# A change to a kernel

A Trainium2 kernel in Tile. Each change is traced through the code before it is run; then its result is given, and at the end why.

## The inputs

From the reference program:

~~~python
D_MODEL = 1024
BATCH = 1
SEQ = 512
DEPTH = 1
CHUNK = 64
D_PLE = 256
D_FF = 2816
D_CONV = 512
CONV_WIDTH = 31
N_HEADS_GLA = 4
D_GLA_K = 256
D_GLA_V = 512
HEAD_K = D_GLA_K // N_HEADS_GLA
HEAD_V = D_GLA_V // N_HEADS_GLA
GATE_RANK = 16
GATE_TAU = 16.0
D_MIX = D_CONV + D_GLA_V
D_IN = 2 * D_CONV + 2 * D_GLA_K + 2 * D_GLA_V + GATE_RANK
EPS = 1e-6
SPLIT_POINTS = (
    D_CONV,
    2 * D_CONV,
    2 * D_CONV + D_GLA_K,
    2 * D_CONV + 2 * D_GLA_K,
    2 * D_CONV + 2 * D_GLA_K + D_GLA_V,
    2 * D_CONV + 2 * D_GLA_K + 2 * D_GLA_V,
)
kernel_name = "hymba_conformer_gla_macaron_block"
_drawn_inputs = setup_inputs
def setup_inputs(seed: int = 0) -> dict:
    key = jax.random.key(seed)
    ks = jax.random.split(key, 24)
    f32 = jnp.float32
    def w(k, shape, fan_in):
        return jax.random.normal(k, shape, f32) * (fan_in ** -0.5)
    def gain(k, shape):
        return 1.0 + 0.05 * jax.random.normal(k, shape, f32)
    def bias(k, shape, scale=0.02):
        return scale * jax.random.normal(k, shape, f32)
    return {
        "x": jax.random.normal(ks[0], (BATCH, SEQ, D_MODEL), f32),
        "p": jax.random.normal(ks[1], (DEPTH, BATCH, SEQ, D_PLE), f32),
        "ffn1_norm": gain(ks[2], (DEPTH, D_MODEL)),
        "ffn1_w_in": w(ks[3], (DEPTH, D_MODEL, 2 * D_FF), D_MODEL),
        "ffn1_w_out": w(ks[4], (DEPTH, D_FF, D_MODEL), D_FF),
        "mix_norm": gain(ks[5], (DEPTH, D_MODEL)),
        "w_in": w(ks[6], (DEPTH, D_MODEL, D_IN), D_MODEL),
        "conv_w": w(ks[7], (DEPTH, CONV_WIDTH, D_CONV), CONV_WIDTH),
        "conv_b": bias(ks[8], (DEPTH, D_CONV)),
        "conv_ln_g": gain(ks[9], (DEPTH, D_CONV)),
        "conv_ln_b": bias(ks[10], (DEPTH, D_CONV)),
        "gate_w_up": w(ks[11], (DEPTH, GATE_RANK, D_GLA_K), GATE_RANK),
        "gate_b": bias(ks[12], (DEPTH, D_GLA_K), 0.1),
        "gla_norm": gain(ks[13], (DEPTH, D_GLA_V)),
        "w_out": w(ks[14], (DEPTH, D_MIX, D_MODEL), D_MIX),
        "ffn2_norm": gain(ks[15], (DEPTH, D_MODEL)),
        "ffn2_w_in": w(ks[16], (DEPTH, D_MODEL, 2 * D_FF), D_MODEL),
        "ffn2_w_out": w(ks[17], (DEPTH, D_FF, D_MODEL), D_FF),
        "ple_norm": gain(ks[18], (DEPTH, D_MODEL)),
        "ple_w_gate": w(ks[19], (DEPTH, D_MODEL, D_MODEL), D_MODEL),
        "ple_w_proj": w(ks[20], (DEPTH, D_PLE, D_MODEL), D_PLE),
        "final_norm": gain(ks[21], (D_MODEL,)),
    }
def setup_inputs(seed=0):
    import zlib
    import numpy as np
    out = dict(_drawn_inputs(seed))
    spreads = {}
    factors = {'conv_b': 4.328,
     'conv_ln_g': 2.813,
     'conv_ln_b': 7.918,
     'gate_b': 4.252,
     'gla_norm': 3.4,
     'ffn2_norm': 3.552,
     'ple_norm': 7.471}
    for name, (base, spread) in spreads.items():
        noise = np.random.default_rng([zlib.crc32(name.encode()), seed]).standard_normal(out[name].shape)
        drawn = base * np.exp(spread * noise) if base else spread * noise
        out[name] = __import__('jax').numpy.asarray(drawn.astype(out[name].dtype))
    for name, factor in factors.items():
        out[name] = (out[name] * factor).astype(out[name].dtype)
    return out
~~~

## The kernel

This version passes the check below.

~~~python
from contextlib import ExitStack
import concourse.bass as bass
import concourse.tile as tile
from concourse import mybir
from concourse.masks import make_identity
from concourse._compat import with_exitstack
F32 = mybir.dt.float32
F32R = mybir.dt.float32r
I32 = mybir.dt.int32
AF = mybir.ActivationFunctionType
ALU = mybir.AluOpType
PSUM = bass.MemoryType.PSUM
P = 128
SEQ = 512
D = 1024
DC = D // P
DFF = 2816
D_CONV = 512
WIDTH = 31
PAD = WIDTH - 1
HK = 64
HV = 128
CH = 64
NCH = SEQ // CH
TB = SEQ // P
RANK = 16
D_PLE = 256
EPS = 1e-6
FFN1_CUTS = ((0, 8), (8, 16), (16, 22))
FFN2_CUTS = ((0, 12), (12, 22))
class Ordered:
    def __init__(self, tc, engine):
        self.tc, self.engine, self.on, self.last = tc, engine, False, None
    def __getattr__(self, name):
        call = getattr(self.engine, name)
        def run(*args, **kwargs):
            inst = call(*args, **kwargs)
            if self.on:
                if self.last is not None:
                    self.behind(inst, self.last)
                self.last = inst
            return inst
        return run
    def behind(self, inst, first):
        self.tc.add_manual_dep(inst.ins, first.ins.name,
                               mybir.DependencyInfo(mybir.DependencyClass.NoSync, mybir.DependencyReason.DATA),
                               reason="order")
@with_exitstack
def block_kernel(ctx: ExitStack, tc: tile.TileContext, a: dict, out: bass.AP):
    nc = tc.nc
    pe, dve, act = (Ordered(tc, e) for e in (nc.tensor, nc.vector, nc.scalar))
    pool = nc.gpsimd
    def in_order(on):
        for e in (pe, dve, act):
            e.on, e.last = on, None
    cp = ctx.enter_context(tc.tile_pool(name="const", bufs=1))
    big = ctx.enter_context(tc.tile_pool(name="big", bufs=1))
    wp = ctx.enter_context(tc.tile_pool(name="w", bufs=1))
    tp = ctx.enter_context(tc.tile_pool(name="tmp", bufs=2))
    pp = ctx.enter_context(tc.tile_pool(name="ps", bufs=8, space=PSUM))
    uid = [0]
    def nm(s):
        uid[0] += 1
        return f"{s}_{uid[0]}"
    NA = 41
    NCV = 4
    def bt(dt=F32, s="a"):
        return big.tile([P, SEQ], dt, tag="A", bufs=NA, name=nm(s))
    def cvt(dt=F32, s="cv"):
        return big.tile([P, SEQ], dt, tag="CV", bufs=NCV, name=nm(s))
    def tmp(s, w=SEQ, dt=F32, bufs=2):
        return tp.tile([P, w], dt, tag=s, bufs=bufs, name=nm(s))
    def bank():
        return pp.tile([P, SEQ], F32, tag="mm", bufs=7, name=nm("ps"))
    def aux():
        return pp.tile([P, SEQ], F32, tag="aux", bufs=1, name=nm("ax"))
    ident = cp.tile([P, P], F32, name="ident")
    make_identity(nc, ident)
    ones = cp.tile([P, 1], F32, name="ones")
    pool.memset(ones, 1.0)
    negh = cp.tile([P, 16], F32, name="negh")
    pool.memset(negh, -0.5)
    vecs = [("ffn1_norm", 8), ("mix_norm", 8), ("ffn2_norm", 8), ("ple_norm", 8),
            ("conv_b", 4), ("conv_ln_g", 4), ("conv_ln_b", 4), ("gate_b", 2), ("gla_norm", 4)]
    nrow = sum(n for _, n in vecs) - 8
    vcols = {}
    def columns(names, n, tile_name, queue):
        row = cp.tile([n, P], F32, name=tile_name + "r")
        col = cp.tile([P, n], F32, name=tile_name)
        r0 = 0
        for name, m in names:
            queue.dma_start(out=row[r0:r0 + m, :], in_=a[name][0].rearrange("(r p) -> r p", p=P))
            for c in range(m):
                vcols[name, c] = col[:, r0 + c:r0 + c + 1]
            r0 += m
        ps = bank()
        pe.transpose(ps[:, 0:n], row, ident[:n, :n])
        return dve.tensor_copy(col, ps[:, 0:n])
    def vec(name, c):
        return vcols[name, c]
    warm = cp.tile([P, 1], F32, name="warm")
    act.copy(warm, ones)
    in_order(True)
    columns(vecs[:1], 8, "vcol1", nc.sync)
    xt = [[None, None] for _ in range(TB)]
    def load_x(e):
        for t in range(TB):
            xt[t][e] = bt(s="x")
            nc.sync.dma_start(out=xt[t][e], in_=a["x"][0, t * P:(t + 1) * P, e * SEQ:(e + 1) * SEQ])
    def split(src, s, alloc=bt):
        hi, lo = alloc(F32R, s + "H"), alloc(F32R, s + "L")
        h_, l_ = hi, lo
        if len(src.shape) == 3:
            h_, l_ = (t.rearrange("p (k c) -> p k c", k=src.shape[1]) for t in (hi, lo))
        act.copy(h_, src)
        dve.tensor_tensor(out=l_, in0=src, in1=h_.bitcast(F32), op=ALU.subtract)
        return hi, lo
    def gsplit(src, g, s):
        hi = bt(F32R, s + "H")
        act.activation(hi, src, AF.Copy, scale=g)
        lo = bt(F32R, s + "L")
        dve.scalar_tensor_tensor(out=lo, in0=src, scalar=g, in1=hi.bitcast(F32),
                                 op0=ALU.mult, op1=ALU.subtract)
        return hi, lo
    def load(src, k0, nk, c0, ncol):
        raw = wp.tile([P, 2048], F32, tag="raw", bufs=2, name=nm("wr"))
        r3 = raw[:, :nk * ncol].rearrange("p (k c) -> p k c", k=nk)
        nc.sync.dma_start(out=r3, in_=src[k0 * P:(k0 + nk) * P, c0:c0 + ncol]
                          .rearrange("(k p) c -> p k c", p=P))
        return r3
    def parts(r3):
        nk, nc_ = r3.shape[1], r3.shape[2]
        hi = wp.tile([P, 1024], F32R, tag="wh", bufs=6, name=nm("wh"))
        lo = wp.tile([P, 1024], F32R, tag="wl", bufs=6, name=nm("wl"))
        h3 = hi[:, :nk * nc_].rearrange("p (k c) -> p k c", k=nk)
        l3 = lo[:, :nk * nc_].rearrange("p (k c) -> p k c", k=nk)
        act.copy(h3, r3)
        dve.tensor_tensor(out=l3, in0=r3, in1=h3.bitcast(F32), op=ALU.subtract)
        return h3, l3
    def weights(src, k0, nk, c0, ncol, cut):
        r3 = load(src, k0, nk, c0, ncol)
        return [parts(r3[:, :, c:c + cut]) for c in range(0, ncol, cut)]
    def weights_k(src, k0, nk, c0):
        r3 = load(src, k0, nk, c0, SEQ)
        return [parts(r3[:, k:k + 2, :]) for k in range(0, nk, 2)]
    def mm3(ps, wh, wl, xh, xl, first, last):
        pe.matmul(ps, wh, xh, start=first, stop=False)
        pe.matmul(ps, wh, xl, start=False, stop=False)
        pe.matmul(ps, wl, xh, start=False, stop=last)
    def ahead(src, c0, ncol):
        r3 = load(src, 0, DC, c0, ncol)
        blocks = []
        for c in range(0, ncol, P):
            w = []
            for k in range(0, DC, 4):
                hi, lo = (bt(F32R, "wa").rearrange("p (k c) -> p k c", k=4) for _ in range(2))
                act.copy(hi, r3[:, k:k + 4, c:c + P])
                dve.tensor_tensor(out=lo, in0=r3[:, k:k + 4, c:c + P], in1=hi.bitcast(F32), op=ALU.subtract)
                w.append((hi, lo))
            blocks.append(w)
        return blocks
    def rows_of(w, k):
        (wh, wl), kk = (w[k // 4], k % 4) if isinstance(w, list) else (w, k)
        return wh[:, kk, :], wl[:, kk, :]
    def zblock(w, x, mid=None):
        ps = bank()
        for k in range(DC):
            if k == 4 and mid is not None:
                mid()
            wh, wl = rows_of(w, k)
            mm3(ps, wh, wl, *x[k], k == 0, k == DC - 1)
        return ps
    def rsqrt_mean(ss, n, w, bufs=3, between=None):
        ms = tmp("ms", 16)[:, :w]
        dve.tensor_scalar(ms, ss, 1.0 / n, EPS, ALU.mult, ALU.add)
        r = tmp("rs0", 16)[:, :w]
        pool.tensor_tensor(out=r, in0=ms, in1=negh[:, :w], op=ALU.pow)
        if between is not None:
            between()
        t = tmp("rs1", 16)[:, :w]
        dve.tensor_tensor(out=t, in0=r, in1=r, op=ALU.mult)
        dve.tensor_tensor(out=t, in0=t, in1=ms, op=ALU.mult)
        dve.tensor_scalar(t, t, -0.5, 1.5, ALU.mult, ALU.add)
        rs = tmp(f"rs{bufs}", 16, bufs=bufs)[:, :w]
        dve.tensor_tensor(out=rs, in0=r, in1=t, op=ALU.mult)
        return rs
    def spread(col, copy=True):
        ps = aux()
        for j in range(TB):
            pe.matmul(ps[:, j * P:(j + 1) * P], col[:, j:j + 1].to_broadcast([P, P]), ident,
                      start=True, stop=True)
        if not copy:
            return ps
        bc = tmp("bc", bufs=3)
        act.copy(bc, ps)
        return bc
    def colsum(srcs):
        ps = aux()
        n = 0
        for s in srcs:
            for j in range(TB):
                pe.matmul(ps[:, n * TB + j:n * TB + j + 1], s[:, j * P:(j + 1) * P], ones,
                          start=True, stop=True)
            n += 1
        if n == 1:
            return ps[:, 0:TB]
        t = tmp("cs", 16)[:, :TB]
        dve.tensor_reduce(out=t, in_=ps[:, :n * TB].rearrange("p (n j) -> p j n", j=TB),
                          axis=mybir.AxisListType.X, op=ALU.add)
        return t
    class Norm:
        def __init__(self):
            self.acc = tmp("sqacc", bufs=1)
            self.n = 0
        def add(self, h):
            if self.n == 0:
                act.activation(self.acc, h, AF.Square)
            else:
                sq = tmp("sq")
                act.activation(sq, h, AF.Square)
                dve.tensor_tensor(out=self.acc, in0=self.acc, in1=sq, op=ALU.add)
            self.n += 1
        def rows(self):
            return rsqrt_mean(colsum([self.acc]), D, TB)
        def finish(self):
            return spread(self.rows())
    ffn1_in = a["ffn1_w_in"][0]
    hT = [big.tile([P, SEQ], F32, tag="H", bufs=DC, name=nm("h")) for _ in range(DC)]
    hg, xps = [], []
    def turn_x(c):
        ps = bank()
        for t in range(TB):
            pe.transpose(ps[:, t * P:(t + 1) * P], xt[t][c // 4][:, (c % 4) * P:(c % 4 + 1) * P], ident)
        xps.append(ps)
    def split_x(c):
        hg.append(gsplit(xps[c], vec("ffn1_norm", c), "hg"))
    def take(ps, w, ks, x, which=(0, 1, 2)):
        for k in ks:
            xh, xl = x[k]
            for i in which:
                pe.matmul(ps, w[i == 2][:, k, :], xl if i == 1 else xh,
                          start=(k == 0 and i == 0), stop=(k == DC - 1 and i == 2))
    ssx = tmp("ssx", 16)
    def square_x(e, ts):
        for t in ts:
            junk = tmp("sq")
            act.activation(junk, xt[t][e], AF.Square, accum_out=ssx[:, 2 * t + e:2 * t + e + 1])
    load_x(0)
    raw_g0 = load(ffn1_in, 0, DC, 0, P)
    load_x(1)
    raw_u0 = load(ffn1_in, 0, DC, DFF, P)
    for c in range(4):
        turn_x(c)
    pg0, pu0 = bank(), bank()
    square_x(0, (0, 1, 2))
    split_x(0)
    split_x(1)
    wg0 = parts(raw_g0)
    raw_g1 = load(ffn1_in, 0, DC, P, P)
    take(pg0, wg0, (0, 1), hg, (0, 1))
    take(pg0, wg0, (0, 1), hg, (2,))
    split_x(2)
    take(pg0, wg0, (2,), hg)
    split_x(3)
    take(pg0, wg0, (3,), hg)
    act.copy(hT[0], xps[0])
    square_x(0, (3,))
    square_x(1, (0, 1))
    dve.tensor_copy(hT[1], xps[1])
    turn_x(4)
    split_x(4)
    turn_x(5)
    take(pg0, wg0, (4,), hg)
    split_x(5)
    act.copy(hT[2], xps[2])
    dve.tensor_copy(hT[3], xps[3])
    wu0 = parts(raw_u0)
    raw_u1 = load(ffn1_in, 0, DC, DFF + P, P)
    turn_x(6)
    take(pg0, wg0, (5,), hg)
    split_x(6)
    turn_x(7)
    take(pu0, wu0, (0, 1), hg)
    take(pg0, wg0, (6,), hg)
    split_x(7)
    take(pu0, wu0, (2, 3), hg)
    take(pg0, wg0, (7,), hg)
    square_x(1, (2, 3))
    take(pu0, wu0, range(4, DC), hg)
    early = (parts(raw_g1), parts(raw_u1))
    for c in range(4, DC, 2):
        act.copy(hT[c], xps[c])
        dve.tensor_copy(hT[c + 1], xps[c + 1])
    def constants():
        columns(vecs[1:], nrow, "vcol", act)
        cwrow = bt(s="cwrow")[0:WIDTH, :]
        act.dma_start(out=cwrow, in_=a["conv_w"][0])
        cw = cp.tile([P, 4 * WIDTH], F32, name="cw")
        ps = bank()
        for c in range(4):
            pe.transpose(ps[:, c * WIDTH:(c + 1) * WIDTH], cwrow[:, c * P:(c + 1) * P], ident[:WIDTH, :WIDTH])
        dve.tensor_copy(cw, ps[:, 0:4 * WIDTH])
        gwu = cp.tile([2 * RANK, 2 * P], F32, name="gwu")
        for i in range(2):
            act.dma_start(out=gwu[i * RANK:(i + 1) * RANK, :], in_=a["gate_w_up"][0])
        mean = cp.tile([P, P], F32, name="mean")
        pool.memset(mean, 1.0 / D_CONV)
        zero = cp.tile([P, HV], F32, name="zero")
        pool.memset(zero, 0.0)
        m1 = cp.tile([P, 4, CH], F32, name="m1")
        m2 = cp.tile([P, 4, CH], F32, name="m2")
        mask = cp.tile([P, 4, CH], I32, name="mask")
        pool.memset(m1, 1.0)
        pool.memset(m2, 1.0)
        pool.affine_select(out=m1, in_=m1, compare_op=ALU.is_gt, fill=0.0, base=0,
                           pattern=[[0, 4], [-1, CH]], channel_multiplier=1)
        pool.affine_select(out=m2, in_=m2, compare_op=ALU.is_gt, fill=0.0, base=-CH,
                           pattern=[[0, 4], [-1, CH]], channel_multiplier=1)
        pool.tensor_copy(mask[0:CH], m1[0:CH])
        pool.tensor_copy(mask[CH:P], m2[CH:P])
        nbias = cp.tile([P, 2], F32, name="nbias")
        for j in range(2):
            dve.tensor_scalar(nbias[:, j:j + 1], vec("gate_b", j), -1.0, None, ALU.mult)
        return cw, gwu, mean, zero, mask, nbias
    made = []
    def first_rows():
        pe.on = False
        s2 = ssx[:, 0:2 * TB].rearrange("p (t e) -> p t e", e=2)
        dve.tensor_tensor(out=ssx[:, 8:8 + TB], in0=s2[:, :, 0], in1=s2[:, :, 1], op=ALU.add)
        made.append(constants())
        in_order(False)
        return spread(rsqrt_mean(ssx[:, 8:8 + TB], D, TB))
    def ffn(w_in, w_out, hg, rows, gname, cuts, early=None, meanwhile={}):
        rsb = None
        norm = Norm()
        nhg = []
        for f0, f1 in cuts:
            acts = []
            for f in range(f0, f1, 2):
                if early is None:
                    wg = weights(w_in, 0, DC, f * P, 2 * P, P)
                    wu = weights(w_in, 0, DC, DFF + f * P, 2 * P, P)
                else:
                    wg, wu = [None, early[0]], [None, early[1]]
                out = [None, None]
                if early is not None:
                    out[0] = pg0, pu0
                    early = None
                for i in range(2):
                    if out[i] is None:
                        out[i] = zblock(wg[i], hg), zblock(wu[i], hg)
                    if rsb is None:
                        out[1] = zblock(wg[1], hg), zblock(wu[1], hg)
                        rsb = rows()
                    pg, pu = out[i]
                    g1 = tmp("g1")
                    dve.tensor_tensor(out=g1, in0=pg, in1=rsb, op=ALU.mult)
                    s = tmp("s")
                    act.activation(s, g1, AF.Silu)
                    u1 = tmp("u1")
                    dve.tensor_tensor(out=u1, in0=pu, in1=rsb, op=ALU.mult)
                    m = tmp("m")
                    dve.tensor_tensor(out=m, in0=u1, in1=s, op=ALU.mult)
                    acts.append(split(m, "act", cvt if f - f0 < 2 else bt))
            nk = (f1 - f0) // 2
            for n in range(0, DC, 2):
                wa = [weights(w_out, f0 + i * nk, nk, n * P, 2 * P, P) for i in range(2)]
                if f1 == cuts[-1][1] and n in meanwhile:
                    meanwhile[n]()
                for i in range(2):
                    ps = bank()
                    for k in range(2 * nk):
                        wh, wl = wa[k // nk][i]
                        mm3(ps, wh[:, k % nk, :], wl[:, k % nk, :], *acts[k],
                            k == 0, k == 2 * nk - 1)
                    h = hT[n + i]
                    dve.scalar_tensor_tensor(out=h, in0=ps, scalar=0.5, in1=h,
                                             op0=ALU.mult, op1=ALU.add)
                    if f1 == cuts[-1][1]:
                        nhg.append(gsplit(h, vec(gname, n + i), "hg"))
                        norm.add(h)
        return nhg, norm
    w_in = a["w_in"][0]
    w_ahead = []
    meanwhile = {2: lambda: w_ahead.append(ahead(w_in, D_CONV, 2 * P)),
                 4: lambda: w_ahead.append(ahead(w_in, 0, 2 * P))}
    hg, norm = ffn(ffn1_in, a["ffn1_w_out"][0], hg, first_rows, "mix_norm", FFN1_CUTS, early, meanwhile)
    cw, gwu, mean, zero, mask, nbias = made[0]
    C_Q, C_K = 2 * D_CONV, 2 * D_CONV + 256
    C_V, C_R, C_G = C_K + 256, C_K + 768, C_K + 1280
    in_order(True)
    def pair(c0):
        r3 = load(w_in, 0, DC, c0, 2 * P)
        return [r3[:, :, i * P:(i + 1) * P] for i in range(2)]
    glu, acc, conv = [], [cvt() for _ in range(4)], []
    def conv_steps(c):
        y, g, tap = acc[c], glu[c], cw[:, c * WIDTH:(c + 1) * WIDTH]
        dve.tensor_scalar(y, g, tap[:, PAD:WIDTH], vec("conv_b", c), ALU.mult, ALU.add)
        yield
        for w in range(PAD):
            late = PAD - w
            dve.scalar_tensor_tensor(out=y[:, late:], in0=g[:, 0:SEQ - late], scalar=tap[:, w:w + 1],
                                     in1=y[:, late:], op0=ALU.mult, op1=ALU.add)
            yield
    turn = [0]
    def taps(n):
        for _ in range(n):
            if not conv:
                return
            i = turn[0] % min(2, len(conv))
            turn[0] += 1
            try:
                next(conv[i])
            except StopIteration:
                conv.pop(i)
    def glu_gate(ps):
        t = tmp("g1")
        dve.tensor_tensor(out=t, in0=ps, in1=rsb, op=ALU.mult)
        sg = tmp("s")
        act.activation(sg, t, AF.Sigmoid)
        return sg
    def glu_value(ps):
        a1 = tmp("u1")
        dve.tensor_tensor(out=a1, in0=ps, in1=rsb, op=ALU.mult)
        return a1
    def glu_out(a1, sg):
        g = bt(s="glu")
        dve.tensor_tensor(out=g, in0=a1, in1=sg, op=ALU.mult)
        glu.append(g)
        conv.append(conv_steps(len(glu) - 1))
    wb, wa = w_ahead
    pb = zblock(wb[0], hg)
    raw_b, raw_a = pair(D_CONV + 2 * P), pair(2 * P)
    graw = wp.tile([P, DC, RANK], F32, tag="graw", bufs=1, name="graw")
    nc.sync.dma_start(out=graw, in_=w_in[:, C_G:C_G + RANK].rearrange("(k p) c -> p k c", p=P))
    gz = bt(s="gz")
    pool.memset(gz, 0.0)
    gw = wp.tile([P, 1024], F32R, tag="wh", bufs=6, name="gw").rearrange("p (k c) -> p k c", k=DC)
    for i in range(2):
        act.copy(gw[:, 4 * i:4 * i + 4, :], gz.rearrange("p (k c) -> p k c", k=4))
    act.copy(gw[:, :, 0:RANK], graw)
    dve.tensor_tensor(out=gw[:, :, RANK:2 * RANK], in0=graw, in1=gw[:, :, 0:RANK].bitcast(F32),
                      op=ALU.subtract)
    w2b = [parts(raw_b[0])]
    pa = zblock(wa[0], hg)
    w2b.append(parts(raw_b[1]))
    rs = rsqrt_mean(colsum([norm.acc]), D, TB)
    mid = []
    pb1 = zblock(wb[1], hg, lambda: mid.append(spread(rs)))
    rsb = mid[0]
    rs2 = tmp("rs2", 16, bufs=1)[:, :TB]
    sg = glu_gate(pb)
    a1 = glu_value(pa)
    w2a = [parts(raw_a[0])]
    glu_out(a1, sg)
    sg = glu_gate(pb1)
    raw_q = pair(C_Q)
    taps(5)
    pa = zblock(wa[1], hg)
    taps(3)
    glu_out(glu_value(pa), sg)
    ps = bank()
    for k in range(DC):
        pe.matmul(ps, gw[:, k, :], hg[k][0], start=(k == 0), stop=False)
        pe.matmul(ps, gw[:, k, :], hg[k][1], start=False, stop=(k == DC - 1))
    glr = bt(s="glr")
    taps(2)
    dve.tensor_tensor(out=glr[0:2 * RANK, :], in0=ps[0:2 * RANK, :], in1=rsb[0:2 * RANK, :], op=ALU.mult)
    w2a.append(parts(raw_a[1]))
    raw_k = pair(C_K)
    pb = zblock(w2b[0], hg)
    taps(6)
    sg = glu_gate(pb)
    pa = zblock(w2a[0], hg)
    wq = [parts(raw_q[0])]
    taps(5)
    glu_out(glu_value(pa), sg)
    pb = zblock(w2b[1], hg)
    wq.append(parts(raw_q[1]))
    raw_v = [load(w_in, 0, 4, C_V, SEQ)]
    taps(6)
    wk = [parts(raw_k[0])]
    sg = glu_gate(pb)
    keep = bt(s="keep")
    pool.memset(keep, 1.0)
    pool.memset(keep.rearrange("p (c t) -> p c t", t=CH)[:, :, 0:1], 0.0)
    gps = []
    for j in range(2):
        ps = bank()
        pe.matmul(ps, gwu[:, j * P:(j + 1) * P], glr[0:2 * RANK, :], start=True, stop=True)
        gps.append(ps)
    pa = zblock(w2a[1], hg)
    mns, exs = [], []
    for j in range(2):
        ab, mn = bt(s="ab"), bt(s="mn")
        act.activation(ab, gps[j], AF.Abs, bias=vec("gate_b", j))
        act.activation(mn, gps[j], AF.Relu, bias=nbias[:, j:j + 1], scale=-1.0)
        mns.append(mn)
        exs.append(ab)
    for ex in exs:
        act.activation(ex, ex, AF.Exp, scale=-1.0)
        act.activation(ex, ex, AF.Ln, bias=1.0)
    cums, epos, eneg, edec, decay, ends = [], [], [], [], [], []
    taps(3)
    for j in range(2):
        dve.tensor_tensor(out=mns[j], in0=mns[j], in1=exs[j], op=ALU.add)
        cum = bt(s="cum")
        dve.tensor_tensor_scan(cum, keep, mns[j], 0.0, op0=ALU.mult, op1=ALU.add)
        en_ = tmp(f"ends{j}", 16, bufs=1)[:, :NCH]
        dve.tensor_scalar(en_, cum.rearrange("p (c t) -> p c t", t=CH)[:, :, CH - 1],
                          -1.0 / 16.0, None, ALU.mult)
        ends.append(en_)
        cums.append(cum)
        ep, en = bt(s="ep"), bt(s="en")
        act.activation(en, cum, AF.Exp, scale=1.0 / 16.0)
        act.activation(ep, cum, AF.Exp, scale=-1.0 / 16.0)
        epos.append(ep)
        eneg.append(en)
        taps(1)
    glu_out(glu_value(pa), sg)
    qdec, qneg, kneg, kpos, kdec = [], [], [], [], []
    def end_decay(j):
        ed = bt(s="ed")
        for c in range(NCH):
            cs = slice(c * CH, (c + 1) * CH)
            act.activation(ed[:, cs], cums[j][:, cs], AF.Exp, bias=ends[j][:, c:c + 1], scale=1.0 / 16.0)
        edec.append(ed)
        dc = cp.tile([P, NCH], F32, name=nm("decay"))
        dve.tensor_copy(dc, epos[j].rearrange("p (c t) -> p c t", t=CH)[:, :, CH - 1])
        decay.append(dc)
    def q_out(j, ps):
        qn, q_a, q_b = bt(s="q"), bt(s="q"), bt(s="q")
        pool.memset(q_b[0:HK, :], 0.0)
        dve.tensor_tensor(out=qn, in0=ps, in1=eneg[j], op=ALU.mult)
        dve.tensor_tensor(out=q_a, in0=ps, in1=epos[j], op=ALU.mult)
        act.copy(q_b[HK:P, :], q_a[HK:P, :])
        pool.memset(q_a[HK:P, :], 0.0)
        qneg.append(qn)
        qdec.extend([q_a, q_b])
    def k_out(j, ps):
        for lst, e in ((kdec, edec), (kneg, eneg), (kpos, epos)):
            t = bt(s="k")
            dve.tensor_tensor(out=t, in0=ps, in1=e[j], op=ALU.mult)
            lst.append(t)
    def vparts(i):
        return parts(raw_v[i // 2][:, 2 * (i % 2):2 * (i % 2) + 2, :])
    q0 = zblock(wq[0], hg)
    wk.append(parts(raw_k[1]))
    raw_v.append(load(w_in, 4, 4, C_V, SEQ))
    end_decay(0)
    taps(5)
    q1 = zblock(wq[1], hg)
    q_out(0, q0)
    wv = [vparts(0)]
    taps(3)
    k0 = zblock(wk[0], hg)
    q_out(1, q1)
    wv.append(vparts(1))
    end_decay(1)
    taps(3)
    k1 = zblock(wk[1], hg)
    k_out(0, k0)
    wv.append(vparts(2))
    taps(2)
    def tokblock(w, t):
        ps = bank()
        ts = slice(t * P, (t + 1) * P)
        for k in range(DC):
            wh, wl = w[k // 2]
            xh, xl = hg[k]
            pe.matmul(ps, xh[:, ts], wh[:, k % 2, :], start=(k == 0), stop=False)
            pe.matmul(ps, xl[:, ts], wh[:, k % 2, :], start=False, stop=False)
            pe.matmul(ps, xh[:, ts], wl[:, k % 2, :], start=False, stop=(k == DC - 1))
        return ps
    vt, kdt = [], []
    dve.tensor_tensor(out=rs2, in0=rs, in1=rs, op=ALU.mult)
    raw_r = [load(w_in, 0, 4, C_R, SEQ)]
    def rparts(i):
        return parts(raw_r[i // 2][:, 2 * (i % 2):2 * (i % 2) + 2, :])
    wr = []
    for t in range(TB):
        if t == 0:
            wv.append(vparts(3))
            raw_r.append(load(w_in, 4, 4, C_R, SEQ))
        ps = tokblock(wv, t)
        if t == 0:
            k_out(1, k1)
        v = bt(s="v")
        act.activation(v, ps, AF.Copy, scale=rs2[:, t:t + 1])
        vt.append(v)
        if t == 0:
            for j in range(2):
                kp = bank()
                for i in range(TB):
                    pe.transpose(kp[:, i * P:(i + 1) * P], kdec[j][:, i * P:(i + 1) * P], ident)
                kd = bt(s="kdt")
                act.copy(kd, kp)
                kdt.append(kd)
        taps(3)
        if t in (1, 2):
            wr.append(rparts(t - 1))
        taps(3)
    sc, states, kvs = [], [[None], [None]], []
    def score(h):
        j, d0 = h // 2, (h % 2) * HK
        s = bt(s="sc").rearrange("p (c t) -> p c t", t=P)
        pool.memset(s, 0.0)
        ps = bank()
        p4 = ps.rearrange("p (u c t) -> p u c t", u=2, t=CH)
        for u, (kk, qq) in enumerate(((kneg[j], qdec[h]), (kpos[j], qneg[j]))):
            for c in range(NCH):
                s0 = (c % 2) * CH
                cs = slice(c * CH, (c + 1) * CH)
                pe.matmul(p4[s0:s0 + CH, u, c // 2, :], kk[d0:d0 + HK, cs], qq[d0:d0 + HK, cs],
                          start=True, stop=True)
        for i in range(2):
            hs = slice(i * CH, (i + 1) * CH)
            act.copy(s[hs, :, hs], p4[hs, 0])
            dve.copy_predicated(s[hs, :, hs], mask[hs], p4[hs, 1])
            taps(1)
        sc.append(s)
    def chunk_sums(j):
        kvb = [bank(), bank()]
        for c in range(NCH - 1):
            s0 = (c % 2) * CH
            for i in range(2):
                h = 2 * j + i
                pe.matmul(kvb[c % 2][i * HK:(i + 1) * HK, (c // 2) * HV:(c // 2 + 1) * HV],
                          kdt[j][s0:s0 + CH, (c // 2) * P + i * HK:(c // 2) * P + (i + 1) * HK],
                          vt[c // 2][s0:s0 + CH, h * HV:(h + 1) * HV], start=True, stop=True)
        kvs.append(kvb)
    def state(j, c):
        st = states[j]
        s4 = st[-1][1] if c % 4 else bt(s="st")
        s = s4[:, (c % 4) * HV:(c % 4 + 1) * HV]
        kv = kvs[j][c % 2][:, (c // 2) * HV:(c // 2 + 1) * HV]
        if c == 0:
            dve.tensor_copy(s, kv)
        else:
            dve.scalar_tensor_tensor(out=s, in0=st[-1][0], scalar=decay[j][:, c:c + 1],
                                     in1=kv, op0=ALU.mult, op1=ALU.add)
        st.append((s, s4))
    score(0)
    chunk_sums(0)
    score(1)
    for c in range(NCH - 1):
        state(0, c)
        if c % 2:
            taps(1)
    chunk_sums(1)
    score(2)
    for c in range(NCH - 1):
        state(1, c)
        if c % 2:
            taps(1)
    score(3)
    wr += [rparts(2), rparts(3)]
    ops = []
    so = tmp("so", 16, bufs=1)
    for t in range(TB):
        ps = bank()
        todo = [(h, None) for h in range(4)]
        todo += [(h, i) for h in range(4) for i in range(2) if t or i or h == 3]
        for n, (h, i) in enumerate(todo):
            vs = slice(h * HV, (h + 1) * HV)
            if i is None:
                pe.matmul(ps[:, vs], sc[h][:, t, :], vt[t][:, vs], start=(n == 0), stop=False)
            else:
                c = 2 * t + i
                pe.matmul(ps[i * CH:(i + 1) * CH, vs], qdec[h][:, c * CH:(c + 1) * CH],
                          states[h // 2][c][0] if c else zero, start=False, stop=(n >= len(todo) - 2))
        junk = tmp("sq")
        for h in range(4):
            vs = slice(h * HV, (h + 1) * HV)
            act.activation(junk[:, vs], ps[:, vs], AF.Square, accum_out=so[:, 4 * t + h:4 * t + h + 1])
        ops.append(ps)
        taps(3)
    by_t = "p (t h) -> p t h"
    so3 = so.rearrange(by_t, h=4)
    dve.tensor_tensor(out=so3, in0=so3, in1=rs2.unsqueeze(2).to_broadcast([P, TB, 4]), op=ALU.mult)
    rso = rsqrt_mean(so, HV * HK, 16, between=lambda: taps(2))
    rso3 = rso.rearrange(by_t, h=4)
    dve.scalar_tensor_tensor(out=rso3, in0=rso3, scalar=HK ** -0.5,
                             in1=rs.unsqueeze(2).to_broadcast([P, TB, 4]), op0=ALU.mult, op1=ALU.mult)
    ytok = []
    for t in range(TB):
        y = bt(s="y")
        for h in range(4):
            vs = slice(h * HV, (h + 1) * HV)
            act.activation(y[:, vs], ops[t][:, vs], AF.Copy, scale=rso[:, 4 * t + h:4 * t + h + 1])
        ytok.append(y)
    mix = [None] * 8
    half = [None] * 8
    def part(ps, w, ks, first, last):
        for k in ks:
            mm3(ps, *rows_of(w, k), *mix[k], first and k == ks[0], last and k == ks[-1])
    def first_part(n, w):
        ps = bank()
        part(ps, w, range(4, 8), True, False)
        half[n] = (w, ps)
    raw_o = [load(a["w_out"][0], 0, DC, n * P, 2 * P) for n in (0, 2)]
    def oparts(n):
        return parts(raw_o[n // 2][:, :, (n % 2) * P:(n % 2 + 1) * P])
    wo = []
    for t in range(TB):
        ps = tokblock(wr, t)
        if t < 2:
            wo.append(oparts(t))
        r = tmp("s")
        act.activation(r, ps, AF.Silu, scale=rs[:, t:t + 1])
        taps(5)
        dve.tensor_tensor(out=ytok[t], in0=ytok[t], in1=r, op=ALU.mult)
    raw_o += [load(a["w_out"][0], 0, DC, n * P, 2 * P) for n in (4, 6)]
    taps(124)
    yps = []
    for h in range(4):
        ps = bank()
        for t in range(TB):
            pe.transpose(ps[:, t * P:(t + 1) * P], ytok[t][:, h * HV:(h + 1) * HV], ident)
        yps.append(ps)
    for h in range(4):
        mix[4 + h] = gsplit(yps[h], vec("gla_norm", h), "yg")
    pbt = [bt(s="ptok") for _ in range(2)]
    ptok = [pbt[t // 2][:, (t % 2) * D_PLE:(t % 2 + 1) * D_PLE] for t in range(TB)]
    for t in range(TB):
        nc.sync.dma_start(out=ptok[t], in_=a["p"][0, 0, t * P:(t + 1) * P, :])
    mub = aux()
    first_part(0, wo[0])
    for c in range(4):
        pe.matmul(mub, mean, acc[c], start=(c == 0), stop=(c == 3))
    wo.append(oparts(2))
    sqs = []
    for c in range(4):
        dve.tensor_tensor(out=acc[c], in0=acc[c], in1=mub, op=ALU.subtract)
        sq = bt(s="lnsq")
        act.activation(sq, acc[c], AF.Square)
        sqs.append(sq)
        if c == 2:
            dve.tensor_tensor(out=sqs[0], in0=sqs[0], in1=sqs[1], op=ALU.add)
    first_part(1, wo[1])
    dve.tensor_tensor(out=sqs[0], in0=sqs[0], in1=sqs[2], op=ALU.add)
    wo.append(oparts(3))
    dve.tensor_tensor(out=sqs[0], in0=sqs[0], in1=sqs[3], op=ALU.add)
    first_part(2, wo[2])
    sums = colsum([sqs[0]])
    rln = rsqrt_mean(sums, D_CONV, TB)
    wo.append(oparts(4))
    first_part(3, wo[3])
    rln = spread(rln, copy=False)
    yc = []
    for c in range(4):
        t = bt(s="yc")
        dve.tensor_tensor(out=t, in0=acc[c], in1=rln, op=ALU.mult)
        act.activation(t, t, AF.Silu, bias=vec("conv_ln_b", c), scale=vec("conv_ln_g", c))
        yc.append(t)
    wo.append(oparts(5))
    for c in range(4):
        mix[c] = split(yc[c], "yc")
    first_part(4, wo[4])
    wo.append(oparts(6))
    first_part(5, wo[5])
    pT = []
    for k in range(2):
        ps = aux()
        for t in range(TB):
            pe.transpose(ps[:, t * P:(t + 1) * P], ptok[t][:, k * P:(k + 1) * P], ident)
        hi, lo = bt(F32R, "pTH"), bt(F32R, "pTL")
        act.copy(hi, ps)
        dve.tensor_tensor(out=lo, in0=ps, in1=hi.bitcast(F32), op=ALU.subtract)
        pT.append((hi, lo))
    first_part(6, wo[6])
    in_order(False)
    norm = Norm()
    nhg = []
    def wout_b(n, w, ps):
        part(ps, w, range(0, 4), False, True)
        h = hT[n]
        dve.tensor_tensor(out=h, in0=ps, in1=h, op=ALU.add)
        nhg.append(gsplit(h, vec("ffn2_norm", n), "hg"))
        norm.add(h)
    for n in range(7):
        wout_b(n, *half[n])
    first_part(7, oparts(7))
    wout_b(7, *half[7])
    hg, norm = ffn(a["ffn2_w_in"][0], a["ffn2_w_out"][0], nhg, norm.finish, "ple_norm", FFN2_CUTS)
    rs = None
    gfin = [bt(s="gfin") for _ in range(2)]
    for i in range(2):
        nc.gpsimd.dma_start(out=gfin[i], in_=a["final_norm"][i * SEQ:(i + 1) * SEQ].partition_broadcast(P))
    hf = [bt(s="hf") for _ in range(TB)]
    ssf = tmp("ssf", 16, bufs=1)
    for e in range(2):
        es = slice(e * SEQ, (e + 1) * SEQ)
        (wph, wpl), = weights(a["ple_w_proj"][0], 0, 2, e * SEQ, SEQ, SEQ)
        wg = [weights(a["ple_w_gate"][0], 2 * i, 2, e * SEQ, SEQ, SEQ)[0] for i in range(4)]
        for t in range(TB):
            ts = slice(t * P, (t + 1) * P)
            pt, pq, ps = bank(), bank(), bank()
            for k in range(2):
                xh, xl = pT[k]
                pe.matmul(pq, xh[:, ts], wph[:, k, :], start=(k == 0), stop=False)
                pe.matmul(pq, xl[:, ts], wph[:, k, :], start=False, stop=False)
                pe.matmul(pq, xh[:, ts], wpl[:, k, :], start=False, stop=(k == 1))
            ppr = tmp("u1")
            act.copy(ppr, pq)
            for c in range(4):
                pe.transpose(pt[:, c * P:(c + 1) * P], hT[4 * e + c][:, ts], ident)
            for k in range(DC):
                wh, wl = wg[k // 2]
                xh, xl = hg[k]
                pe.matmul(ps, xh[:, ts], wh[:, k % 2, :], start=(k == 0), stop=False)
                pe.matmul(ps, xl[:, ts], wh[:, k % 2, :], start=False, stop=False)
                pe.matmul(ps, xh[:, ts], wl[:, k % 2, :], start=False, stop=(k == DC - 1))
            if rs is None:
                rs = norm.rows()
            sg = tmp("s")
            act.activation(sg, ps, AF.Sigmoid, scale=rs[:, t:t + 1])
            dve.tensor_tensor(out=sg, in0=sg, in1=ppr, op=ALU.mult)
            hn = hf[t] if e == 0 else tmp("g1")
            dve.tensor_tensor(out=hn, in0=pt, in1=sg, op=ALU.add)
            junk = tmp("sq")
            act.activation(junk, hn, AF.Square, accum_out=ssf[:, 2 * t + e:2 * t + e + 1])
            if e == 0:
                continue
            st = tmp("st", 16)
            dve.tensor_tensor(out=st[:, 0:1], in0=ssf[:, 2 * t:2 * t + 1],
                              in1=ssf[:, 2 * t + 1:2 * t + 2], op=ALU.add)
            rf = rsqrt_mean(st[:, 0:1], D, 1)
            for i, hh in enumerate((hf[t], hn)):
                y = tmp("m")
                gs = slice(i * SEQ, (i + 1) * SEQ)
                dve.scalar_tensor_tensor(out=y, in0=hh, scalar=rf, in1=gfin[i],
                                         op0=ALU.mult, op1=ALU.mult)
                nc.sync.dma_start(out=out[0, ts, gs], in_=y)
_INS = ["x", "p", "ffn1_norm", "ffn1_w_in", "ffn1_w_out", "mix_norm", "w_in", "conv_w", "conv_b",
        "conv_ln_g", "conv_ln_b", "gate_w_up", "gate_b", "gla_norm", "w_out", "ffn2_norm",
        "ffn2_w_in", "ffn2_w_out", "ple_norm", "ple_w_gate", "ple_w_proj", "final_norm"]
def kernel(**inputs):
    import numpy as np
    import concourse.bacc as bacc
    from concourse.bass_utils import run_bass_kernel_spmd
    nc = bacc.Bacc("TRN2", target_bir_lowering=False, num_devices=1)
    arrays, aps = {}, {}
    for name in _INS:
        v = np.ascontiguousarray(inputs[name])
        arrays[f"in_{name}"] = v
        aps[name] = nc.dram_tensor(f"in_{name}", v.shape, mybir.dt.from_np(v.dtype), kind="ExternalInput").ap()
    out = nc.dram_tensor("out", (1, SEQ, D), F32, kind="ExternalOutput").ap()
    with tile.TileContext(nc) as tc:
        block_kernel(tc, aps, out)
    r = run_bass_kernel_spmd(nc, [arrays], core_ids=[0])
    return r.results[0]["out"]
~~~

## The check

Each version is built for the chip and then run in the instruction-level simulator with its race detector on. The run must end, and the outputs must be finite and agree with the reference within bounds. A version can fail by a data race, a semaphore race, a deadlock, NaN or inf, wrong values, a read of memory that it has not written, or a refusal by the build. The simulator fills memory that was never written with NaN and refuses most reads of bytes that still belong to an earlier tile. Tile gives a tile its slot at its first write; tiles of one tag take their slots in the order in which the code first writes them, while other ready work may be reordered; a deadlock over slots is found when the kernel is built.

## Change 1, to the kernel above

~~~diff
--- before.py
+++ after.py
@@ -128,15 +128,20 @@
         nc.sync.dma_start(out=r3, in_=src[k0 * P:(k0 + nk) * P, c0:c0 + ncol]
                           .rearrange("(k p) c -> p k c", p=P))
         return r3
-    def parts(r3):
+    def high(r3):
         nk, nc_ = r3.shape[1], r3.shape[2]
         hi = wp.tile([P, 1024], F32R, tag="wh", bufs=6, name=nm("wh"))
         lo = wp.tile([P, 1024], F32R, tag="wl", bufs=6, name=nm("wl"))
         h3 = hi[:, :nk * nc_].rearrange("p (k c) -> p k c", k=nk)
         l3 = lo[:, :nk * nc_].rearrange("p (k c) -> p k c", k=nk)
         act.copy(h3, r3)
+        return h3, l3, r3
+    def low(w):
+        h3, l3, r3 = w
         dve.tensor_tensor(out=l3, in0=r3, in1=h3.bitcast(F32), op=ALU.subtract)
         return h3, l3
+    def parts(r3):
+        return low(high(r3))
     def weights(src, k0, nk, c0, ncol, cut):
         r3 = load(src, k0, nk, c0, ncol)
         return [parts(r3[:, :, c:c + cut]) for c in range(0, ncol, cut)]
@@ -160,8 +165,8 @@
             blocks.append(w)
         return blocks
     def rows_of(w, k):
-        (wh, wl), kk = (w[k // 4], k % 4) if isinstance(w, list) else (w, k)
-        return wh[:, kk, :], wl[:, kk, :]
+        part, kk = (w[k // 4], k % 4) if isinstance(w, list) else (w, k)
+        return part[0][:, kk, :], part[1][:, kk, :]
     def zblock(w, x, mid=None):
         ps = bank()
         for k in range(DC):
@@ -429,8 +434,8 @@
         glu.append(g)
         conv.append(conv_steps(len(glu) - 1))
     wb, wa = w_ahead
-    pb = zblock(wb[0], hg)
     raw_b, raw_a = pair(D_CONV + 2 * P), pair(2 * P)
+    pb0 = zblock(wb[0], hg)
     graw = wp.tile([P, DC, RANK], F32, tag="graw", bufs=1, name="graw")
     nc.sync.dma_start(out=graw, in_=w_in[:, C_G:C_G + RANK].rearrange("(k p) c -> p k c", p=P))
     gz = bt(s="gz")
@@ -439,47 +444,52 @@
     for i in range(2):
         act.copy(gw[:, 4 * i:4 * i + 4, :], gz.rearrange("p (k c) -> p k c", k=4))
     act.copy(gw[:, :, 0:RANK], graw)
+    w2b = [high(raw_b[0]), high(raw_b[1])]
+    w2a = [high(raw_a[0]), high(raw_a[1])]
     dve.tensor_tensor(out=gw[:, :, RANK:2 * RANK], in0=graw, in1=gw[:, :, 0:RANK].bitcast(F32),
                       op=ALU.subtract)
-    w2b = [parts(raw_b[0])]
-    pa = zblock(wa[0], hg)
-    w2b.append(parts(raw_b[1]))
-    rs = rsqrt_mean(colsum([norm.acc]), D, TB)
+    low(w2b[0])
+    low(w2b[1])
+    raw_q = pair(C_Q)
     mid = []
-    pb1 = zblock(wb[1], hg, lambda: mid.append(spread(rs)))
-    rsb = mid[0]
+    pa0 = zblock(wa[0], hg, lambda: mid.append(colsum([norm.acc])))
+    rs = rsqrt_mean(mid[0], D, TB, between=lambda: low(w2a[0]))
+    rsb = spread(rs)
     rs2 = tmp("rs2", 16, bufs=1)[:, :TB]
-    sg = glu_gate(pb)
-    a1 = glu_value(pa)
-    w2a = [parts(raw_a[0])]
-    glu_out(a1, sg)
+    dve.tensor_tensor(out=rs2, in0=rs, in1=rs, op=ALU.mult)
+    wq = [high(raw_q[0])]
+    pb1 = zblock(wb[1], hg)
+    sg = glu_gate(pb0)
+    v = glu_value(pa0)
+    low(w2a[1])
+    raw_k = pair(C_K)
+    glu_out(v, sg)
+    taps(3)
     sg = glu_gate(pb1)
-    raw_q = pair(C_Q)
-    taps(5)
-    pa = zblock(wa[1], hg)
-    taps(3)
-    glu_out(glu_value(pa), sg)
+    pa1 = zblock(wa[1], hg)
+    low(wq[0])
+    taps(4)
+    glu_out(glu_value(pa1), sg)
     ps = bank()
     for k in range(DC):
         pe.matmul(ps, gw[:, k, :], hg[k][0], start=(k == 0), stop=False)
         pe.matmul(ps, gw[:, k, :], hg[k][1], start=False, stop=(k == DC - 1))
     glr = bt(s="glr")
-    taps(2)
+    taps(3)
     dve.tensor_tensor(out=glr[0:2 * RANK, :], in0=ps[0:2 * RANK, :], in1=rsb[0:2 * RANK, :], op=ALU.mult)
-    w2a.append(parts(raw_a[1]))
-    raw_k = pair(C_K)
     pb = zblock(w2b[0], hg)
-    taps(6)
+    wq.append(high(raw_q[1]))
+    taps(7)
     sg = glu_gate(pb)
     pa = zblock(w2a[0], hg)
-    wq = [parts(raw_q[0])]
+    wk = [high(raw_k[0])]
+    low(wq[1])
+    raw_v = [load(w_in, 0, 4, C_V, SEQ)]
     taps(5)
     glu_out(glu_value(pa), sg)
     pb = zblock(w2b[1], hg)
-    wq.append(parts(raw_q[1]))
-    raw_v = [load(w_in, 0, 4, C_V, SEQ)]
+    low(wk[0])
     taps(6)
-    wk = [parts(raw_k[0])]
     sg = glu_gate(pb)
     keep = bt(s="keep")
     pool.memset(keep, 1.0)
@@ -495,13 +505,13 @@
         ab, mn = bt(s="ab"), bt(s="mn")
         act.activation(ab, gps[j], AF.Abs, bias=vec("gate_b", j))
         act.activation(mn, gps[j], AF.Relu, bias=nbias[:, j:j + 1], scale=-1.0)
+        act.activation(ab, ab, AF.Exp, scale=-1.0)
+        act.activation(ab, ab, AF.Ln, bias=1.0)
         mns.append(mn)
         exs.append(ab)
-    for ex in exs:
-        act.activation(ex, ex, AF.Exp, scale=-1.0)
-        act.activation(ex, ex, AF.Ln, bias=1.0)
+    wk.append(high(raw_k[1]))
     cums, epos, eneg, edec, decay, ends = [], [], [], [], [], []
-    taps(3)
+    taps(4)
     for j in range(2):
         dve.tensor_tensor(out=mns[j], in0=mns[j], in1=exs[j], op=ALU.add)
         cum = bt(s="cum")
@@ -542,49 +552,55 @@
             t = bt(s="k")
             dve.tensor_tensor(out=t, in0=ps, in1=e[j], op=ALU.mult)
             lst.append(t)
-    def vparts(i):
-        return parts(raw_v[i // 2][:, 2 * (i % 2):2 * (i % 2) + 2, :])
+    def rows4(raw, i):
+        return raw[i // 2][:, 2 * (i % 2):2 * (i % 2) + 2, :]
     q0 = zblock(wq[0], hg)
-    wk.append(parts(raw_k[1]))
+    low(wk[1])
     raw_v.append(load(w_in, 4, 4, C_V, SEQ))
+    wv = [high(rows4(raw_v, i)) for i in range(2)]
     end_decay(0)
     taps(5)
     q1 = zblock(wq[1], hg)
     q_out(0, q0)
-    wv = [vparts(0)]
-    taps(3)
+    low(wv[0])
+    low(wv[1])
+    raw_r = [load(w_in, 0, 4, C_R, SEQ)]
+    wv.append(high(rows4(raw_v, 2)))
+    end_decay(1)
+    taps(2)
     k0 = zblock(wk[0], hg)
     q_out(1, q1)
-    wv.append(vparts(1))
-    end_decay(1)
-    taps(3)
+    wv.append(high(rows4(raw_v, 3)))
+    taps(5)
     k1 = zblock(wk[1], hg)
     k_out(0, k0)
-    wv.append(vparts(2))
+    low(wv[2])
+    low(wv[3])
+    raw_r.append(load(w_in, 4, 4, C_R, SEQ))
     taps(2)
     def tokblock(w, t):
         ps = bank()
         ts = slice(t * P, (t + 1) * P)
         for k in range(DC):
-            wh, wl = w[k // 2]
+            wh, wl = w[k // 2][:2]
             xh, xl = hg[k]
             pe.matmul(ps, xh[:, ts], wh[:, k % 2, :], start=(k == 0), stop=False)
             pe.matmul(ps, xl[:, ts], wh[:, k % 2, :], start=False, stop=False)
             pe.matmul(ps, xh[:, ts], wl[:, k % 2, :], start=False, stop=(k == DC - 1))
         return ps
-    vt, kdt = [], []
-    dve.tensor_tensor(out=rs2, in0=rs, in1=rs, op=ALU.mult)
-    raw_r = [load(w_in, 0, 4, C_R, SEQ)]
-    def rparts(i):
-        return parts(raw_r[i // 2][:, 2 * (i % 2):2 * (i % 2) + 2, :])
-    wr = []
+    vt, kdt, wr = [], [], []
     for t in range(TB):
-        if t == 0:
-            wv.append(vparts(3))
-            raw_r.append(load(w_in, 4, 4, C_R, SEQ))
         ps = tokblock(wv, t)
         if t == 0:
+            wr += [high(rows4(raw_r, i)) for i in range(2)]
             k_out(1, k1)
+            taps(5)
+        elif t == 1:
+            low(wr[0])
+            low(wr[1])
+            taps(4)
+        else:
+            taps(8)
         v = bt(s="v")
         act.activation(v, ps, AF.Copy, scale=rs2[:, t:t + 1])
         vt.append(v)
@@ -596,10 +612,6 @@
                 kd = bt(s="kdt")
                 act.copy(kd, kp)
                 kdt.append(kd)
-        taps(3)
-        if t in (1, 2):
-            wr.append(rparts(t - 1))
-        taps(3)
     sc, states, kvs = [], [[None], [None]], []
     def score(h):
         j, d0 = h // 2, (h % 2) * HK
@@ -654,7 +666,7 @@
         if c % 2:
             taps(1)
     score(3)
-    wr += [rparts(2), rparts(3)]
+    wr += [high(rows4(raw_r, i)) for i in (2, 3)]
     ops = []
     so = tmp("so", 16, bufs=1)
     for t in range(TB):
@@ -674,7 +686,9 @@
             vs = slice(h * HV, (h + 1) * HV)
             act.activation(junk[:, vs], ps[:, vs], AF.Square, accum_out=so[:, 4 * t + h:4 * t + h + 1])
         ops.append(ps)
-        taps(3)
+        if t in (1, 2):
+            low(wr[t + 1])
+        taps(2)
     by_t = "p (t h) -> p t h"
     so3 = so.rearrange(by_t, h=4)
     dve.tensor_tensor(out=so3, in0=so3, in1=rs2.unsqueeze(2).to_broadcast([P, TB, 4]), op=ALU.mult)
@@ -699,15 +713,15 @@
         part(ps, w, range(4, 8), True, False)
         half[n] = (w, ps)
     raw_o = [load(a["w_out"][0], 0, DC, n * P, 2 * P) for n in (0, 2)]
-    def oparts(n):
-        return parts(raw_o[n // 2][:, :, (n % 2) * P:(n % 2 + 1) * P])
-    wo = []
+    def ohigh(n):
+        return high(raw_o[n // 2][:, :, (n % 2) * P:(n % 2 + 1) * P])
+    wo = [ohigh(0), ohigh(1)]
     for t in range(TB):
         ps = tokblock(wr, t)
-        if t < 2:
-            wo.append(oparts(t))
         r = tmp("s")
         act.activation(r, ps, AF.Silu, scale=rs[:, t:t + 1])
+        if t < 2:
+            low(wo[t])
         taps(5)
         dve.tensor_tensor(out=ytok[t], in0=ytok[t], in1=r, op=ALU.mult)
     raw_o += [load(a["w_out"][0], 0, DC, n * P, 2 * P) for n in (4, 6)]
@@ -725,10 +739,10 @@
     for t in range(TB):
         nc.sync.dma_start(out=ptok[t], in_=a["p"][0, 0, t * P:(t + 1) * P, :])
     mub = aux()
-    first_part(0, wo[0])
     for c in range(4):
         pe.matmul(mub, mean, acc[c], start=(c == 0), stop=(c == 3))
-    wo.append(oparts(2))
+    first_part(0, wo[0])
+    wo += [ohigh(2), ohigh(3)]
     sqs = []
     for c in range(4):
         dve.tensor_tensor(out=acc[c], in0=acc[c], in1=mub, op=ALU.subtract)
@@ -737,27 +751,28 @@
         sqs.append(sq)
         if c == 2:
             dve.tensor_tensor(out=sqs[0], in0=sqs[0], in1=sqs[1], op=ALU.add)
+    low(wo[2])
+    dve.tensor_tensor(out=sqs[0], in0=sqs[0], in1=sqs[2], op=ALU.add)
+    dve.tensor_tensor(out=sqs[0], in0=sqs[0], in1=sqs[3], op=ALU.add)
     first_part(1, wo[1])
-    dve.tensor_tensor(out=sqs[0], in0=sqs[0], in1=sqs[2], op=ALU.add)
-    wo.append(oparts(3))
-    dve.tensor_tensor(out=sqs[0], in0=sqs[0], in1=sqs[3], op=ALU.add)
+    low(wo[3])
+    wo += [ohigh(4), ohigh(5)]
     first_part(2, wo[2])
-    sums = colsum([sqs[0]])
-    rln = rsqrt_mean(sums, D_CONV, TB)
-    wo.append(oparts(4))
+    rln = rsqrt_mean(colsum([sqs[0]]), D_CONV, TB, between=lambda: low(wo[4]))
     first_part(3, wo[3])
     rln = spread(rln, copy=False)
+    wo.append(ohigh(6))
     yc = []
     for c in range(4):
         t = bt(s="yc")
         dve.tensor_tensor(out=t, in0=acc[c], in1=rln, op=ALU.mult)
         act.activation(t, t, AF.Silu, bias=vec("conv_ln_b", c), scale=vec("conv_ln_g", c))
         yc.append(t)
-    wo.append(oparts(5))
+    low(wo[5])
     for c in range(4):
         mix[c] = split(yc[c], "yc")
     first_part(4, wo[4])
-    wo.append(oparts(6))
+    low(wo[6])
     first_part(5, wo[5])
     pT = []
     for k in range(2):
@@ -780,7 +795,9 @@
         norm.add(h)
     for n in range(7):
         wout_b(n, *half[n])
-    first_part(7, oparts(7))
+    w7 = ohigh(7)
+    low(w7)
+    first_part(7, w7)
     wout_b(7, *half[7])
     hg, norm = ffn(a["ffn2_w_in"][0], a["ffn2_w_out"][0], nhg, norm.finish, "ple_norm", FFN2_CUTS)
     rs = None
~~~

### Trace

1. The diff, hunk by hunk.
- `parts` is divided into `high` (names a `wh` and a `wl` tile, ACT copy into `wh`) and `low` (DVE subtract into `wl`).
- `rows_of` takes the first two entries of a tuple.
- The GLU opening: `raw_b, raw_a = pair(...)` moves above `pb0`. The highs of w2b and w2a move up, `colsum` goes inside `pa0`, `spread(rs)` follows, and `rs2` is computed early.
- Gate section: Exp and Ln join the first loop, and `high(raw_k[1])` follows it.
- q/k/v: `wv` and `raw_r` are loaded and halved earlier, and tap counts change.
- Token loop: `wr` highs at t=0, lows at t=1, the rest later. `tokblock` slices `[:2]`.
- Output projection: `ohigh` pairs, `mub` matmuls before `first_part(0)`, `low(wo[4])` inside `rsqrt_mean`, and `wo.append(ohigh(6))` now before the `yc` loop.
- `w7` is built by `ohigh(7)` and `low`.

2. Is every `wl` tile written before it is read? `low(w2b[0])` and `low(w2b[1])` precede `zblock(w2b[0])`. `low(w2a[0])` runs in `between`, and `low(w2a[1])` before `raw_k`. `low(wq[0])` and `low(wq[1])` precede q0 and q1. `low(wk[0])` and `low(wk[1])` precede k0 and k1. `low(wv[0..3])` all precede `tokblock(wv, 0)`. `low(wr[0])` and `low(wr[1])` are at t=1, and `low(wr[2])` and `low(wr[3])` in the output loop, before `tokblock(wr, 0)`. `low(wo[0])` and `low(wo[1])` are in the `tokblock(wr, t)` loop; `wo[2]` to `wo[6]` each get a low before their `first_part`. No unwritten `wl` read exists.

3. Could `raw` (bufs=2) block? Slots go b, a, q, k, v0, v1, r0, r1, o0, o1, o2, o3.
- q needs b free: both w2b lows come before `pair(C_Q)`.
- k needs a: `low(w2a[1])` comes just before `pair(C_K)`.
- v0 needs q: `low(wq[1])` comes before the load.
- v1 needs k: `low(wk[1])` comes before.
- r0 needs v0 (wv lows 0, 1), and r1 needs v1 (wv lows 2, 3); both hold.
- o0 and o1 need the wr lows, all earlier.
- o3 needs o1, read by highs and lows of wo2 and wo3. Those are later in the code, but they do not depend on o3, so the DMA only waits.

4. Operands of moved work: `mid[0]` is the aux bank `ps[:, 0:TB]`, a DVE input to `tensor_scalar`. Its only matmuls are in `colsum`, in a bank other than the one `pa0` accumulates in. By the Trainium skill's PSUM page, a group's bits are cleared only in its own bank, so the running sum of `pa0` survives. `spread(rs)` takes the single aux slot after that read; the DVE read depends on nothing from `spread`. This closes. `rs2` is written from `rs` before `act.activation(v, ps, AF.Copy, scale=rs2...)`.

5. The `wh` ring (bufs=6), first writes in code order: gw, w2b0, w2b1, w2a0, w2a1, wq0 fill six. Then:
- wq1 takes the place of gw, whose gate matmuls precede it.
- wk0 follows w2b0, after `pb = zblock(w2b[0])`.
- wk1 follows w2a0; its zblock is earlier.
- wv0 and wv1 need w2b1 and w2a1, both consumed before q0.
- wv2 and wv3 need wq0 and wq1; q1 is issued before both.
- wr0 and wr1 need wk0 and wk1; k1 is issued before.
- wr2 and wr3 need wv0 and wv1, free after the fourth `tokblock(wv, t)`.
- wo0 and wo1 take wv2 and wv3.
- wo2 and wo3 take wr0 and wr1, and wo4 and wo5 take wr2 and wr3, all free after the `tokblock(wr, t)` loop.
No cycle appears up to wo5.

6. The seventh output tile: wo6. When does wo0 become free? `first_part(0, wo[0])` reads only `range(4, 8)`, and `half[n] = (w, ps)` keeps `w`. The remaining reader is `wout_b(0, *half[0])`, with `part(ps, w, range(0, 4), False, True)`. Tile wo0 is [P, 8, 128], one 1024-column slot, so rows 0 to 3 share it. The same is true of wo1 to wo5. At wo6, all six slots are therefore held until some `wout_b`.

7. What does `wout_b(0)` need? It reads `mix[0]` to `mix[3]`, which come from `mix[c] = split(yc[c], "yc")`, whose `act.copy(h_, src)` is on ACT. Every other `wout_b` needs the same four. Its own PE instructions come after `in_order(False)`, so they are not chained behind `first_part(6)` and can be scheduled early.

8. Where is the ACT copy for wo6 relative to the splits? `in_order(True)` has been on since the first FFN, and `Ordered.run` puts a dependency from each ACT instruction to the previous one. Previously the copy of `oparts(6)` stood after the loop `mix[c] = split(...)` and `first_part(4, wo[4])`, so the four ACT split copies ran first, `wout_b(0)` could finish, and wo0's slot came free. Now the lines are `rln = spread(rln, copy=False)`, then `wo.append(ohigh(6))`, then the `yc` loop with its four Silu activations, then the splits.

9. Is that a closed cycle?
- The copy `act.copy(h3, r3)` for wo6 is the first write of the seventh `wh` tile and needs a slot.
- The slot needs the last read of one of wo0 to wo5, all in a `wout_b`.
- `wout_b` needs `mix[0]`, so `act.activation(t, t, AF.Silu...)` and the split copy of `yc[0]`.
- Those are chained on ACT behind the wo6 copy.
Could a slot be freed otherwise? The earlier `wh` tiles (the first FFN's, gw, w2*, wq, wk, wv, wr) have already been replaced by these six, and `tag="wh", bufs=6` is fixed. Could the scheduler lift the Silu above the copy? The manual dependency forbids it. Nothing opens the cycle, and it is independent of timing.

10. Does splitting the `wl` tile help? `low(wo[6])` is the first write of its `wl`, after the splits, so `wl` alone would be workable. The `wh` half is not, as its first write is in `high`. `ohigh(7)` comes after `in_order(False)` and adds no further obstacle.

11. Weighing. The moved lows, raw reuse and aux reuse all close, and no operand changes engine or memory. The wo6 copy is blocked on every schedule: six live `wh` slots, and their release sits behind the same ACT chain. The forecast is that slot allocation finds this cycle at build, before any values can be compared.

Verdict before the run: it deadlocks (chance of passing: 3 in 100).

### Result

The version deadlocked.

~~~text
DeadlockException: Deadlock detected!
Tile wh_746_4084 (needed by I-4086, InstTensorCopy from kernel.py::37) is waiting for a slot of tag 'wh' of pool 'w' (bufs=6); all of that tag's slots are held by wh_695_3782, wh_697_3785, wh_725_3995, wh_727_3998, wh_734_4031, wh_736_4034.
Tile ax_765_4152 (needed by I-4153, InstMatmult from kernel.py::37) is waiting for a slot of tag 'aux' of pool 'ps' (bufs=1); all of that tag's slots are held by ax_762_4143.
Tile wr_802_4361 (needed by I-4362, InstDMACopy from kernel.py::128) is waiting for a slot of tag 'raw' of pool 'w' (bufs=2); all of that tag's slots are held by wr_708_3924, wr_797_4351.
If the tiles on a line above must be live at the same time, raise bufs= for their tag or give some of them another tag.
  line 866, in kernel: with tile.TileContext(nc) as tc:
~~~

## Trying a fix

Steps 6 to 9 found this fault: `wh_746` is wo6, and holders `wh_695` to `wh_736` are wo0 to wo5. The `ax_765` and `wr_802` lines follow from the stalled ACT chain. The copy must come after the four `yc` splits, its place before the change.

~~~diff
--- before.py
+++ after.py
@@ -762,5 +762,4 @@
     first_part(3, wo[3])
     rln = spread(rln, copy=False)
-    wo.append(ohigh(6))
     yc = []
     for c in range(4):
@@ -773,4 +772,5 @@
         mix[c] = split(yc[c], "yc")
     first_part(4, wo[4])
+    wo.append(ohigh(6))
     low(wo[6])
     first_part(5, wo[5])
~~~

The Silu and split instructions no longer wait for the wo6 copy, so `mix[0]` to `mix[3]` are made, the unchained `wout_b(0)` matmuls run, and wo0 gives up both its `wh` and `wl` slots. Tile counts and sizes stay as they were. The seven `mm` banks kept in `half` were already held in the passing version. The remaining risk is a later slot fault or a wrong value that the build stop hid; the traced operands make that unlikely. Chance of passing: 92 in 100.

The patched version passed the check.

The pass confirms that the early wo6 copy closed the cycle, and that no later fault stopped this build; the patched version was not run on a chip. The patch cures the fault and gives up one early placement: this copy ahead of the Silu activations and splits. The words "must come after the four `yc` splits" hold while wo0 to wo5 hold all six `wh` slots and the copy stands in the ACT chain.

## Why change 1 failed

The rule that decides the case is in the code: a tile's first write needs a slot, and on an engine that `Ordered` chains, every later instruction in the chain waits with it. Six `wh` slots are held until some `wout_b`, and each `wout_b` needs splits that the change put behind the seventh first write. Before the change, `wo.append(oparts(6))` stood after those splits, so a `wout_b` could run and free a slot.

On a chip. The build stops while the instructions are being ordered, so no program exists and nothing reaches a chip.

The trace in hindsight. Steps 6 to 9 decided it, and they hold. The result bears out step 9: the scheduler did not lift a Silu over the copy. The patched version restores one position and passes with the other moved copies and subtracts in place, so none of those needed undoing. Step 10's view that `wl` alone would be workable fits that pass, but was not run by itself.

To carry over. When a tile's first write moves earlier on an engine whose instructions are chained by manual dependencies, count the tiles of its tag still waiting for a later reader. If they fill every slot, check that at least one of them has no reader left that needs a result that the same chain now places behind that write.
